# A change to a kernel

A Trainium2 kernel in raw Bass. Each change is traced through the code before it is run; then its result is given, and at the end why.

## The inputs

From the reference program:

~~~python
D_MODEL = 1024
BATCH = 1
SEQ = 512
DEPTH = 1
CONV_CH = D_MODEL
CONV_WIDTH = 31
HEAD_DIM = 64
N_Q_HEADS = 16
N_KV_HEADS = 2
GROUP = N_Q_HEADS // N_KV_HEADS
ATTN_W = N_Q_HEADS * HEAD_DIM
KV_W = N_KV_HEADS * HEAD_DIM
WINDOW = 128
BLOCK = 128
ROPE_THETA = 10000.0
PEER_HEADS = 8
N_KEYS = 128
N_EXPERTS = N_KEYS * N_KEYS
PEER_DKEY = 256
PEER_DHALF = PEER_DKEY // 2
PEER_TOPK = 16
PEER_CHUNK = 128
IN_COLS = 2 * CONV_CH + ATTN_W + 2 * KV_W + 2 * D_MODEL
EPS = 1e-6
NEG = -1e30
PLE_DIM = 256
D_FF = 2816
GLA_HEADS = 4
GLA_DK = 128
GLA_DV = 256
GLA_LOWRANK = 16
GLA_TAU = 16.0
GLA_CHUNK = 64
DSA_HEADS = 8
DSA_LATENT = 128
IDX_HEADS = 8
IDX_DIM = 64
TOPK_MAX = 256
Q_BLOCK = 128
REL_BUCKETS = 32
REL_MAX_DIST = 128
D_IN = sum(IN_SIZES)
_drawn_inputs = setup_inputs
def setup_inputs(seed=0):
    out = dict(first_inputs(seed))
    for name, value in second_inputs(seed + 1).items():
        if name != "x":
            out[name + "_2"] = value
    return out
def setup_inputs(seed=0):
    import zlib
    import numpy as np
    out = dict(_drawn_inputs(seed))
    spreads = {}
    factors = {'norm1_g': 4.358,
     'b_in': 5.183,
     'conv_b': 5.337,
     'conv_ln_g': 4.688,
     'conv_ln_b': 8.0,
     'attn_sinks': 8.0,
     'norm2_g': 5.932,
     'gla_alpha_b_2': 4.569,
     'gla_out_norm_2': 3.973,
     'ckv_norm_2': 6.699,
     'ffn2_norm_2': 3.331,
     'ple_norm_2': 6.674}
    for name, (base, spread) in spreads.items():
        noise = np.random.default_rng([zlib.crc32(name.encode()), seed]).standard_normal(out[name].shape)
        drawn = base * np.exp(spread * noise) if base else spread * noise
        out[name] = __import__('jax').numpy.asarray(drawn.astype(out[name].dtype))
    for name, factor in factors.items():
        out[name] = (out[name] * factor).astype(out[name].dtype)
    return out
~~~

## The kernel

This version passes the check below. Parts that the changes do not touch are left out, as marked.

~~~python
from contextlib import ExitStack
import numpy as np
import concourse.bass as bass
from concourse import mybir
F32 = mybir.dt.float32
BF16 = mybir.dt.bfloat16
F32R = mybir.dt.float32r
I32 = mybir.dt.int32
U32 = mybir.dt.uint32
ALU = mybir.AluOpType
ACT = mybir.ActivationFunctionType
AX = mybir.AxisListType
P = 128
S = 512
D = 1024
KT = D // P
NB = S // P
TAPS = 31
HEADS, HD = 16, 64
PH, NKEY, TOPK = 8, 128, 16
# ... lines 21 to 24 left out
GH, GDV = 4, 256
DH = 8
# ... lines 27 to 29 left out
TAKEN = -3e38
RING = 4
# ... lines 32 to 34 left out
STREAM = [
    ("glu", 16), ("q", 8), ("kv", 3), ("gates", 16), ("attn_o", 8), ("conv_out", 8), ("w_out", 8),
    ("peer_heads", 48), ("peer_u", 96), ("peer_v", 128),
    ("f1_in", 44), ("f1_out", 22),
    ("misc", 1), ("ik", 1), ("iq", 4), ("dkv", 1), ("gqk", 8), ("gv", 8), ("wide2", 32),
    ("gla_out", 8), ("dsa_out", 8), ("mix_out", 8),
    ("f2_in", 44), ("f2_out", 22), ("ple_proj", 2), ("ple_gate", 8),
]
START = {}
SLOTS = 0
# ... lines 45 to 51 stand in the diff
        for _i in range(_k):
            ORDINAL[START[_name] + _i] = len(ORDINAL)
COLS = [
    ("norm1", 8), ("b_glu", 16), ("b_q", 8), ("b_k", 2), ("b_gates", 16), ("conv_w", 8 * TAPS),
    ("conv_b", 8), ("ln_g", 8), ("ln_b", 8), ("norm2", 8), ("final1", 8), ("ffn1_n", 8),
# ... lines 57 to 65 left out
SQ = {"ident": 0, "mean": 128, "rot": 256, "iota": 384}
def tiles_of(slot):
    return slot.rearrange("p (k c) -> p k c", k=KT)
def view(ap, *dims):
    return bass.AP(tensor=ap.tensor, offset=ap.offset, ap=[ap.ap[0], *[list(d) for d in dims]])
def after(e, sem, n):
    if n > 0:
        e.wait_ge(sem, n)
def build(nc, a, out):
    ctx = ExitStack()
    def sb(c, name, shape, dt=F32):
        return c.enter_context(nc.sbuf_tensor(name, shape, dt))
    def sem(name):
        return ctx.enter_context(nc.semaphore("s_" + name))
    def sems(prefix, *names):
        return [sem(prefix + x) for x in names]
    def pair(c, shape, plain, rounded):
        with ExitStack() as here:
            x = sb(here, plain, shape, F32)
        return x, sb(c, rounded, shape, F32R)
    X = sb(ctx, "x_res", [P, KT, S])
    with ExitStack() as _a:
        H = sb(_a, "h_norm", [P, KT, S])
    with ExitStack() as _a:
        Hh = sb(_a, "h_norm_hi", [P, KT, S], F32R)
    Hl = sb(ctx, "h_low", [P, KT, S], F32R)
# ... lines 92 to 97 stand in the diff
    PS = ctx.enter_context(nc.psum_tensor("ps", [P, 8, 512], F32))
    ident = sq[:, SQ["ident"]:SQ["ident"] + P]
    mean = sq[:, SQ["mean"]:SQ["mean"] + P]
    rot = sq[:, SQ["rot"]:SQ["rot"] + P]
    iota = sq[:, SQ["iota"]:SQ["iota"] + P]
    def c_(name, i=0):
        return cst[:, COL[name] + i:COL[name] + i + 1]
    arrive = [sem(f"slot{r}") for r in range(RING)]
    slot_done = sem("slot_done")
    s_hi, s_lo = sem("slot_hi"), sem("slot_lo")
# ... lines 108 to 110 left out
    n_sq, n_mm, n_root, n_inv, n_np, n_nh, n_h = sems(
# ... lines 112 to 115 left out
    def slot(e, n):
        e.wait_ge(arrive[n % RING], 16 * (n // RING + 1))
        return ring[:, n % RING, :]
    def slot_hi(e, parts, n, buffers):
        after(e, slot_done, n - buffers + 1)
        e.wait_ge(arrive[n % RING], 16 * (n // RING + 1))
        e.activation(parts[:, n % buffers, 0, :], ring[:, n % RING, :], ACT.Copy).then_inc(s_hi, 1)
    def slot_lo(e, parts, n, buffers):
        e.wait_ge(s_hi, ORDINAL[n] + 1)
        e.tensor_tensor(parts[:, n % buffers, 1, :], ring[:, n % RING, :],
                        parts[:, n % buffers, 0, :].bitcast(F32), ALU.subtract).then_inc(s_lo, 1)
# ... lines 127 to 129 left out
    def slot_tiles(e, parts, n, buffers):
        return [tiles_of(x) for x in slot_parts(e, parts, n, buffers)]
    def product3(e, psum, w2, k, x2, start, stop):
        for v, (wv, xv) in enumerate(THREE):
            mm = e.matmul(psum, w2[wv][:, k, :], x2[xv], start=start and v == 0, stop=stop and v == 2)
        return mm
    def norm_root_act(e, i, ready=None):
        e.activation(root_warm[:, :], c_("one"), ACT.Sqrt)
        for k in range(KT):
# ... lines 139 to 141 left out
            e.activation(norm_sq[:, k % 2, :], X[:, k, :], ACT.Square).then_inc(n_sq, 1)
# ... lines 143 to 161 left out
    def norm_parts_act(e, j, high, t):
        for k in range(KT):
            e.wait_ge(n_np, KT * j + k + 1)
            e.activation(high[:, k, :], t[:, k % t.shape[1], :], ACT.Copy).then_inc(n_nh, 1)
    def norm_parts_dve(e, j, gain, high, low, t, late=1):
        for k in range(KT + late):
            if k < KT:
                normed_row(e, t[:, k % t.shape[1], :], k, gain).then_inc(n_np, 1)
            if k >= late:
                m_ = k - late
                e.wait_ge(n_nh, KT * j + m_ + 1)
                e.tensor_tensor(low[:, m_, :], t[:, m_ % t.shape[1], :],
                                high[:, m_, :].bitcast(F32), ALU.subtract).then_inc(n_h, 1)
    def stream_sp(e):
        e.dma_start(cst[:, :], a["cols"]).then_inc(s_const, 16)
        e.dma_start(X[:, :, :], a["xT"].rearrange("(k p) s -> p k s", p=P)).then_inc(s_const, 16)
# ... lines 178 to 183 stand in the diff
            if 4 <= n - START["peer_heads"] < len(BEFORE_V) + 4:
                peer_sp_out(e, n - START["peer_heads"] - 4)
    m = ExitStack()
    with ExitStack() as last:
        q_hi = sb(last, "m1_merged_hi", [P, KT, S], F32R)
# ... lines 189 to 209 stand in the diff
    osb = sb(m, "o_tokens", [P, NB, P])
    sinks = sb(m, "sinks", [P, HEADS])
    bv = sb(m, "b_v", [P, P])
# ... lines 213 to 216 left out
    m1_in, m1_pos, m1_zero, m1_ang, m1_trig = sems("m1_", "in", "positions", "zero", "angles", "trig")
    g1_gate, g1_done, q_out = sems("m1_", "glu_gate", "glu_done", "q_out")
    k_out, k_rot, k_cos, k_done, v_done = sems("m1_", "k_out", "k_rot", "k_cos", "k_done", "v_done")
# ... lines 220 to 233 stand in the diff
        for p in range(KT):
            for j in range(2):
                w2 = slot_tiles(e, w1, n_glu + 2 * p + j, 2)
                after(e, g1_done, p - 1)
# ... lines 238 to 244 stand in the diff
        for t in range(KT):
# ... lines 246 to 281 stand in the diff
                for n in range(NB):
                    mm = e.matmul(PS[:, 2 * h + n // 2, (n % 2) * 256:(n % 2) * 256 + 256],
                                  qr[:, b, n * P:(n + 1) * P], kz[:, g * 2 + h, n * P:(n + 2) * P],
# ... lines 285 to 287 left out
            for h in range(2):
                e.wait_ge(at_ex, 2 * t + h + 1)
                for c in range(2 * NB):
# ... lines 291 to 296 stand in the diff
                    for c in range(2):
# ... lines 298 to 339 stand in the diff
                    e.wait_ge(m1_merged, k + 1)
                mm = product3(e, PS[:, t % 4, :], w2, k, (q_hi[:, k, :], Q_lo[:, k, :]), k == 0,
                              k == KT - 1)
# ... lines 343 to 345 left out
    def mixer1_act(e):
        e.dma_start(rb[:, :].bitcast(I32), a["positions"].partition_broadcast(P)).then_inc(m1_pos, 16)
        e.dma_start(M[:, :, :], a["band_mask"]).then_inc(m1_in, 16)
        e.dma_start(sinks[:, :], a["sinks"].partition_broadcast(P)).then_inc(m1_in, 16)
        e.dma_start(bv[:, :], a["b_v"].partition_broadcast(P)).then_inc(m1_in, 16)
# ... lines 351 to 357 stand in the diff
        for p in range(KT):
            slot_hi(e, w1, n_glu + 2 * p + 1, 2)
            e.wait_ge(slot_done, n_glu + 2 * p + 1)
            after(e, g1_done, p - 1)
            e.activation(sig2[:, p % 2, :], PS[:, 2 * (p % 2), :], ACT.Sigmoid, bias=c_("b_glu", 2 * p))\
                .then_inc(g1_gate, 1)
            slot_hi(e, w1, n_glu + 2 * p + 2, 2)
        for t in range(KT):
            slot_hi(e, w1, n_q + t + 1, 2)
            e.wait_ge(slot_done, n_q + t + 1)
            e.activation(Q[:, t, :], PS[:, t % 4, :], ACT.Identity, bias=c_("b_q", t)).then_inc(q_out, 1)
        for j in range(2):
# ... lines 370 to 387 stand in the diff
                after(e, at_pv, 2 * t)
                bank = 0 if h else 4
# ... lines 390 to 422 stand in the diff
        e.memset(U[:, :, 0:TAPS - 1], 0.0)
        e.memset(kz[:, :, :], 0.0)
        e.memset(V[:, 0, :], 0.0).then_inc(m1_zero, 1)
        for n in range(n_g):
            slot_lo(e, w1, n, 2)
        e.wait_ge(m1_trig, 2)
# ... lines 429 to 456 stand in the diff
        e.wait_ge(m1_pos, 16)
        e.tensor_scalar(ra[:, :], rb[:, :].bitcast(I32), c_("inv_freq"), None, ALU.mult)
        for shift, dst in ((0.0, sin), (0.25, cos)):
            e.drain()
            e.tensor_scalar(dst[:, :], ra[:, :], 1.0 / TWO_PI, shift, ALU.mult, ALU.add)
            e.drain()
            e.tensor_scalar(dst[:, :], dst[:, :], MAGIC, None, ALU.add)
            e.drain()
            e.tensor_scalar(qr[:, 0, :], dst[:, :], MAGIC, None, ALU.subtract)
            e.drain()
            e.scalar_tensor_tensor(out=dst[:, :], in0=qr[:, 0, :], scalar=-6.28125, in1=ra[:, :],
                                   op0=ALU.mult, op1=ALU.add)
            for part in (-1.9350051879882812e-3, -3.01991598195675e-7):
                e.drain()
                e.scalar_tensor_tensor(out=dst[:, :], in0=qr[:, 0, :], scalar=part, in1=dst[:, :],
                                       op0=ALU.mult, op1=ALU.add)
            if shift:
                e.drain()
                e.tensor_scalar(dst[:, :], dst[:, :], TWO_PI / 4, None, ALU.add)
            e.drain()
# ... lines 477 to 501 stand in the diff
        e.wait_ge(m1_trig, 2)
        for j in range(2):
# ... lines 504 to 506 left out
            e.tensor_tensor(rb[:, :], PS[:, 4 + j, :], sin[:, :], ALU.mult)
            e.drain()
            for half in range(2):
                h = slice(64 * half, 64 * half + 64)
                e.tensor_tensor(kz[h, 2 * j + half, P:], qr[h, j, :], rb[h, :], ALU.add)\
                    .then_inc(k_done, 1)
        for g, t, b in HEAD_TILES:
            e.drain()
            e.wait_ge(at_rot, t + 1)
            e.tensor_tensor(rb[:, :], PS[:, 6, :], sin[:, :], ALU.mult)
# ... lines 517 to 522 stand in the diff
                e.scalar_tensor_tensor(
                    out=Sb[:, h, :, :].rearrange("p n k -> p (n k)"),
                    in0=PS[:, 2 * h:2 * h + 2, :].rearrange("p a b -> p (a b)"),
                    scalar=HD ** -0.5, in1=M[:, :, :].rearrange("p n k -> p (n k)"),
                    op0=ALU.mult, op1=ALU.add)
                e.drain()
                e.tensor_reduce(mx, Sb[:, h, :, :], AX.X, ALU.max)
                e.drain()
                e.tensor_scalar(nm, mx, sinks[:, 2 * t + h:2 * t + h + 1], -1.0, ALU.max, ALU.mult)
# ... lines 532 to 539 stand in the diff
                e.reciprocal(st[:, h, 5, :], st[:, h, 5, :])
                e.drain()
                e.wait_ge(at_pv, 2 * t + h + 1)
                if h == 0:
                    after(e, at_ot, t)
# ... lines 545 to 573 stand in the diff
                                   op0=ALU.mult, op1=ALU.add).then_inc(m1_added, 1)
        norm_root_dve(e, 1)
        stage_end(e, 1)
    m = ExitStack()
    p_lo = sb(m, "peer_x_lo", [P, KT, S], F32R)
    w2p = sb(m, "peer_slots", [P, 2, 2, D], F32R)
# ... lines 580 to 617 left out
    p_keys, p_ev, p_sc, p_top = sems("peer_", "keys", "evacuated", "scores", "top")
    t_gx, t_ge, t_tab, t_tt, t_tabT = sems("gate_", "shifted", "exp", "table", "turned", "table_T")
    w_hot, w_mm, w_ev = sems("w_", "one_hot", "product", "evacuated")
# ... lines 621 to 624 left out
    v_g, v_hi, v_lo, v_out, v_add = sems("v_", "gated", "gated_hi", "gated_lo", "out", "added")
# ... lines 626 to 630 left out
    TURN = UH * PH + 2
    GROUPS = S // WT
    PER = WBLK // WT
    def groups_after(j):
        first, last = TURN + 1, NKEY - 8
# ... lines 636 to 639 left out
    def peer_pe(e):
        e.wait_ge(p_keys, 16)
        for i, (kind, j) in enumerate(BEFORE_V):
# ... lines 643 to 648 left out
            w2 = slot_tiles(e, w2p, n_p + i, 2)
# ... lines 650 to 675 left out
        for j in range(NKEY):
            w2 = slot_parts(e, w2p, n_v + j, 2)
# ... lines 678 to 693 left out
    def peer_act(e):
# ... lines 695 to 698 left out
        for i, (kind, j) in enumerate(BEFORE_V):
            e.wait_ge(slot_done, n_p + i + 1)
            if kind == "q":
                after(e, p_sc, j - 1)
                e.activation(qh[:, j % 2, :], PS[:, i % 2, :], ACT.Copy).then_inc(p_ev, 1)
# ... lines 704 to 708 left out
            if kind == "u":
# ... lines 710 to 712 left out
                for g in groups_after(j):
# ... lines 714 to 717 left out
                    e.activation(view(W_out[:, b % 2, 0, g % PER * WT:], [WBLK, NKEY], [1, WT]),
                                 view(PS[:, 4 + g % 4, :], [1, NKEY], [P, WT]), ACT.Copy).then_inc(w_ev, 1)
# ... lines 720 to 725 left out
        for j in range(NKEY + 2):
            if j >= 2 and j < NKEY:
                e.wait_ge(slot_done, n_v + j - 1)
            if j < NKEY:
                e.wait_ge(v_g, j + 1)
                after(e, slot_done, n_v + j - GBUF + 1 if j >= GBUF else 0)
                e.activation(G_hi[:, j % GBUF, :], GV[:, j % GBUF, :], ACT.Copy).then_inc(v_hi, 1)
# ... lines 733 to 759 left out
    def peer_dve(e):
        norm_parts_dve(e, 1, "norm2", Hh, p_lo, p_normed)
        def top16(values, left, vals, index, n, taken=None):
# ... lines 763 to 765 left out
            for c in range(n):
                e.max_index(index[:, c, 0:8], vals[:, c, 0:8], values(c))
                ins = e.match_replace(left[:, c, :], vals[:, c, 0:8], values(c), TAKEN)
            if taken:
                ins.then_inc(taken, 1)
# ... lines 771 to 777 left out
        for h in range(PH):
            ks = slice(h * TOPK, (h + 1) * TOPK)
# ... lines 780 to 806 left out
        e.tensor_tensor(g2, g2, view(gsum[:, :], [1, NB * PH], [0, TOPK]), ALU.subtract).then_inc(t_gx, 1)
# ... lines 808 to 839 left out
        for j in range(NKEY + 1):
# ... lines 841 to 851 left out
            if j:
# ... lines 853 to 855 left out
                e.tensor_tensor(G_lo[:, i % GBUF, :], GV[:, i % GBUF, :], G_hi[:, i % GBUF, :].bitcast(F32),
                                ALU.subtract).then_inc(v_lo, 1)
        for d in range(KT):
# ... lines 859 to 862 left out
            e.tensor_tensor(X[:, d, :], PS[:, d, :], X[:, d, :], ALU.add).then_inc(v_add, 1)
# ... lines 864 to 867 left out
    f_gate, f_hidden, f_down, f_added = sems("ffn_", "gate", "hidden", "down", "added")
# ... lines 869 to 874 left out
                self.F = [sb(c, f"ffn{n}_hidden_{v}", [P, FT, S], F32R) for v in ("hi", "lo")]
# ... lines 876 to 881 left out
    def ffn_pe(e, f):
        for p in range(FT):
            for j in range(2):
                w2 = slot_tiles(e, f.parts, f.n0 + 2 * p + j, RING)
# ... lines 886 to 892 left out
        for r in range(FT):
            e.wait_ge(f.hidden, f.p0 + r + 1)
            w2 = slot_tiles(e, f.parts, f.nd + r, RING)
# ... lines 896 to 922 left out
    def ffn_dve(e, f):
# ... lines 924 to 934 left out
        for d in range(KT):
# ... lines 936 to 939 left out
            e.scalar_tensor_tensor(out=X[:, d, :], in0=PS[:, d, :], scalar=0.5, in1=X[:, d, :],
                                   op0=ALU.mult, op1=ALU.add).then_inc(f.added, 1)
# ... lines 942 to 954 left out
        att_hi = sb(last, "attended_hi", [P, KT, S], F32R)
        mg_hi = sb(last, "merged_hi", [P, KT, S], F32R)
    wide = sb(m, "wide2", [P, 32, S])
# ... lines 958 to 985 left out
    LO = [0, P, 3 * P, 6 * P, 10 * P]
    bias = sb(m, "bias_by_distance", [P, DH, S])
    qs = sb(m, "dq_static", [P, S])
    BS = sb(m, "bias_and_selection", [P, 10 * P])
    L = sb(m, "dsa_logits", [P, 10 * P])
# ... lines 991 to 999 left out
    b_mm, b_row, b_in, b_dram = sems("bias_", "product", "rows", "in", "dram")
    m2_in, m2_hd, m2_qk, m2_v, m2_decay, m2_wide = sems("m2_", "in", "evac", "qk", "v", "decay", "wide")
    c_root, c_sq, c_mm, c_nd, c_turn, c_tok = sems(
        "ckv_", "root", "square", "mean", "normed", "turned", "tokens")
    i_al, i_alo, i_ax, i_dot, i_rel, i_acc = sems(
        "ix_", "alpha", "alpha_out", "log", "dots", "relu", "sum")
    (l_b, l_d, l_e, l_q, l_k, l_s, l_p, l_el, l_kd, l_kt, l_ko, l_kv, l_st, l_o, l_or, l_on, l_ot,
     l_oo) = sems("gla_", "b", "diff", "exp", "q", "k", "scores", "picked", "el", "kd", "kdT",
                  "kd_out", "kv", "state", "o", "root", "o_norm", "oT", "o_out")
    s_bias, s_turn = sems("bias_", "tiles", "turned")
    s_silu, s_og, s_sg, s_y, s_mg, s_ad = sems(
        "m2_", "silu", "o_gated", "sigmoid", "gla_out", "merged", "added")
    (d_qs, d_bs, d_lg, d_l, d_nm, d_ex, d_nrm, d_tr, d_pt, d_pv, d_o, d_hi, d_lo) = sems(
# ... lines 1013 to 1018 left out
    def mixer2_pe(e):
# ... lines 1020 to 1041 left out
        e.matmul(PS[:, 7, :], mean, norm_sq[:, 0, :], start=True, stop=True).then_inc(c_mm, 1)
# ... lines 1043 to 1049 left out
        for x, (n, h) in enumerate(COMBOS):
            if x % 3 == 0:
                t = x // 3
                w2 = slot_tiles(e, w3, n_qk + t, 2)
# ... lines 1054 to 1068 left out
        for c in range(2):
            for kp in range(4):
                n_ = n_gv + 4 * c + kp
                w2 = [x.rearrange("p (k c) -> p k c", k=2) for x in slot_parts(e, w3, n_, 2)]
# ... lines 1073 to 1155 left out
        for t in range(KT):
            w2 = slot_tiles(e, w3b, n_do + t, 2)
# ... lines 1158 to 1164 left out
        for t in range(KT):
            w2 = slot_tiles(e, w3b, n_mo + t, 2)
# ... lines 1167 to 1176 left out
    def mixer2_act(e):
# ... lines 1178 to 1184 left out
        e.activation(gaT, PS[0:16, 0, :], ACT.Copy).then_inc(m2_hd, 1)
        e.activation(iw[:, :, :].rearrange("p n h -> p (n h)"), PS[:, 1, 0:32], ACT.Copy,
                     scale=8 ** -0.5).then_inc(m2_hd, 1)
        for j, dst in enumerate([ikT] + [iqT[:, t, :] for t in range(4)] + [ckvT[:, :]]):
            e.wait_ge(slot_done, nh + j + 2)
            e.activation(dst, PS[:, 2 + j, :], ACT.Copy).then_inc(m2_hd, 1)
        e.wait_ge(m2_hd, 8)
        e.activation(norm_sq[:, 0, :], ckvT[:, :], ACT.Square).then_inc(c_sq, 1)
        e.wait_ge(c_mm, 1)
        e.activation(norm_r[:, :], PS[:, 7, :], ACT.Sqrt, scale=float(KT), bias=c_("eps")).then_inc(c_root, 1)
        for h in range(GH):
            e.wait_ge(i_al, h + 1)
            ins = e.activation(la[:, h, :], PS[:, h, :], ACT.Identity, bias=c_("alpha_b", h))
        ins.then_inc(i_alo, 1)
        slot_hi(e, w3, n_qk, 2)
        e.wait_ge(b_mm, 1)
        for j in range(2):
            e.activation(rows_[:, j * 320:(j + 1) * 320], PS[0:DH, 4 + j, 0:320], ACT.Copy).then_inc(b_row, 1)
# ... lines 1203 to 1223 left out
        e.activation(ex, ex, ACT.Ln, bias=c_("one")).then_inc(i_ax, 1)
# ... lines 1225 to 1265 left out
        for h in range(DH):
            e.wait_ge(d_nm, h + 1)
            for n in range(NB):
                seg = L[:, LO[n]:LO[n + 1]]
                ins = e.activation(seg, seg, ACT.Exp, bias=dst_[:, 0, n:n + 1], accum_out=dst_[:, 1, n:n + 1])
# ... lines 1271 to 1284 left out
    def mixer2_pool(e):
# ... lines 1286 to 1295 left out
        def low(t):
# ... lines 1297 to 1299 left out
        for h in range(DH):
# ... lines 1301 to 1305 left out
            for n in range(NB):
                ins = e.tensor_tensor(BS[:, LO[n]:LO[n + 1]], bias[:, h, 384 - n * P:512],
# ... lines 1308 to 1315 left out
    def mixer2_dve(e):
# ... lines 1317 to 1337 left out
        for _ in range(SEL // 8):
# ... lines 1339 to 1358 left out
        for h in range(GH):
# ... lines 1360 to 1400 left out
            for n in range(1, NB - 1):
                e.drain()
                ins = e.scalar_tensor_tensor(
# ... lines 1404 to 1409 left out
            for n in range(NB):
                ins = e.tensor_scalar(ot[:, n, :], PS[:, 4 + n // 2, (n % 2) * GDV:(n % 2 + 1) * GDV],
# ... lines 1412 to 1424 left out
        for h in range(DH):
# ... lines 1426 to 1428 left out
            for n in range(NB):
                ins = e.scalar_tensor_tensor(
# ... lines 1431 to 1434 left out
            for n in range(NB):
                ins = e.tensor_reduce(dst_[:, 0, n:n + 1], L[:, LO[n]:LO[n + 1]], AX.X, ALU.max, negate=True)
# ... lines 1437 to 1441 left out
            for n in range(NB):
                seg = L[:, LO[n]:LO[n + 1]]
                ins = e.tensor_scalar(seg, seg, dst_[:, 2, n:n + 1], None, ALU.mult)
# ... lines 1445 to 1474 left out
    def ple_pe(e):
# ... lines 1476 to 1486 left out
        for t in range(KT):
            w2 = slot_tiles(e, w4, npg + t, RING)
# ... lines 1489 to 1523 left out
    with nc.Block() as block:
        @block.sync
        def _(e):
# ... lines 1527 to 1531 left out
        def _(e):
# ... lines 1533 to 1539 left out
        def _(e):
# ... lines 1541 to 1547 left out
        def _(e):
# ... lines 1549 to 1555 left out
        def _(e):
# ... lines 1557 to 1568 left out
def stream_parts(i):
    w_in = i["w_in"][0]
    val, gate, q, k, v, gates = (w_in[:, s:e] for s, e in (
# ... lines 1572 to 1575 left out
    yield "gates", tiles(gates)
# ... lines 1577 to 1584 left out
def stream_parts2(i):
# ... lines 1586 to 1590 left out
    at = np.cumsum([0, 512, 512, 1024, 1024, 16, 1024, 128, 512, 64, 8, 2048])
    gq, gk, gv, gr, ga, dq, dkv, iq, ik, iw, gates = (w[:, s:e] for s, e in zip(at[:-1], at[1:]))
    yield "misc", tiles(np.concatenate([ga, iw, np.zeros((D, P - 24), np.float32)], 1))
    yield "ik", tiles(np.concatenate([ik, ik], 1))
    yield "iq", tiles(iq)
    yield "dkv", tiles(dkv)
    yield "gqk", np.stack([tiles(gq), tiles(gk)], 1).reshape(8, P, D)
    yield "gv", gv.reshape(4, 2, P, 2, 512).transpose(3, 0, 2, 1, 4).reshape(8, P, D)
    yield "wide2", tiles(np.concatenate([gates, gr, dq], 1))
    yield "gla_out", tiles(i["gla_w_out_2"][0])
# ... lines 1601 to 1614 left out
def lay_out(i):
# ... lines 1616 to 1626 left out
    squares = np.concatenate([np.eye(P), np.full((P, P), 1.0 / D), rot,
# ... lines 1628 to 1672 left out
~~~

## The check

Each version is built for the chip and then run in the instruction-level simulator with its race detector on. The run must end, and the outputs must be finite and agree with the reference within bounds. A version can fail by a data race, a semaphore race, a deadlock, NaN or inf, wrong values, a read of memory that it has not written, or a refusal by the build. The simulator fills memory that was never written with NaN and refuses most reads of bytes that still belong to an earlier tile.

## Change 1, to the kernel above

~~~diff
--- before.py
+++ after.py
@@ -45,7 +45,7 @@
 for _name, _k in STREAM:
     START[_name] = SLOTS
     SLOTS += _k
-WHOLE = {"gates", "misc", "ik", "iq", "dkv", "wide2", "gla_out", "ple_proj"}
+WHOLE = {"misc", "ik", "iq", "dkv", "wide2", "gla_out", "ple_proj"}
 ORDINAL = {}
 for _name, _k in STREAM:
     if _name not in WHOLE:
@@ -92,6 +92,8 @@
     ring = sb(ctx, "ring", [P, RING, D])
     cst = sb(ctx, "cst", [P, NCOLS])
     sq = sb(ctx, "squares_const", [P, 512])
+    with ExitStack() as _a:
+        z_b = sb(_a, "m1_attn_hi_b", [P, 3, S], F32R)
     norm_sq = sb(ctx, "norm_sq", [P, 2, S])
     norm_r = sb(ctx, "norm_r", [P, S])
     root_warm = sb(ctx, "root_warm", [P, 1])
@@ -178,6 +180,9 @@
         e.dma_start(sq[:, :], a["squares"]).then_inc(s_const, 16)
         for n in range(SLOTS):
             after(e, slot_done, n - RING + 1)
+            if n == n_co + 4:
+                e.wait_ge(m1_gated, KT)
+                e.dma_start(X[:, :, :], a["xT"].rearrange("(k p) s -> p k s", p=P)).then_inc(m1_back, 16)
             if START["peer_v"] <= n < START["f1_in"]:
                 peer_sp_back(e, n - START["peer_v"])
             e.dma_start(ring[:, n % RING, :], a["stream"][n]).then_inc(arrive[n % RING], 16)
@@ -189,21 +194,19 @@
     U = sb(m, "conv_in", [P, KT, TAPS - 1 + S])
     Y, Y_lo = pair(m, [P, KT, S], "conv_out", "conv_out_lo")
     Q, Q_lo = pair(m, [P, KT, S], "q_raw", "m1_merged_lo")
+    xl = sb(m, "m1_x_lo", [P, KT, S], F32R)
+    w1 = sb(m, "m1_slots", [P, 2, 2, D], F32R)
+    G = sb(m, "gates", [P, KT, S])
+    z_a = sb(m, "m1_attn_hi_a", [P, 3, S], F32R)
     with ExitStack() as last:
-        O_lo = sb(last, "attn_lo", [P, KT, S], F32R)
-    with ExitStack() as first:
-        xh, xl = [sb(first, "m1_x_" + v, [P, KT, S], F32R) for v in ("hi", "lo")]
-        w1 = sb(first, "m1_slots", [P, 2, 2, D], F32R)
-    O = sb(m, "attn_T", [P, KT, S])
-    G = sb(m, "gates", [P, 2 * KT, S])
-    with ExitStack() as last:
-        w1b = sb(last, "m1_last_slots", [P, 2, 2, D], F32R)
-        z_hi = sb(last, "m1_rhs_hi", [P, KT, S], F32R)
+        y_hi = sb(last, "m1_conv_hi", [P, KT, S], F32R)
     kz = sb(m, "k_padded", [P, 4, P + S])
     V = sb(m, "v_tokens", [P, NB + 1, P])
     cos, sin = sb(m, "cos", [P, S]), sb(m, "sin", [P, S])
     M = sb(m, "band_mask", [P, NB, 2 * P])
     qr = sb(m, "q_roped", [P, 2, S])
+    with ExitStack() as last:
+        z_c = sb(last, "m1_attn_hi_c", [P, 2, S], F32R)
     Sb = sb(m, "scores", [P, 2, NB, 2 * P])
     pT = sb(m, "probs_T", [P, 2, 2 * NB, P])
     ra, rb = sb(m, "rope_a", [P, S]), sb(m, "rope_b", [P, S])
@@ -220,14 +223,28 @@
     (at_rot, at_cos, at_qr, at_sc, at_max, at_ex, at_tr, at_pt, at_pv, at_on, at_ot, at_oe,
      at_gate) = sems("at_", "rot", "qcos", "qr", "scores", "max", "exp", "trans", "probsT", "pv",
                      "norm", "oT", "o_out", "gate")
-    m1_ao, m1_gated, m1_sg, m1_zh, m1_zl, m1_merged, m1_added = sems(
-        "m1_", "attn_out", "attn_gated", "sigmoid", "rhs_hi", "rhs_lo", "merged", "added")
-    ln_in, ln_mu, ln_xc, ln_sq, ln_mm, ln_root, ln_g, ln_silu = sems(
-        "ln_", "in", "mean", "centred", "square", "var", "root", "scaled", "silu")
+    m1_gated, m1_sg, m1_zh, m1_zl, m1_sum, m1_sh, m1_merged, m1_added, m1_back = sems(
+        "m1_", "attn_gated", "sigmoid", "rhs_hi", "rhs_lo", "sum", "sum_hi", "merged", "added", "x_back")
+    ln_in, ln_mu, ln_xc, ln_sq, ln_sum, ln_mm, ln_root, ln_g, ln_silu = sems(
+        "ln_", "in", "mean", "centred", "square", "squares", "var", "root", "scaled", "silu")
     n_glu, n_q, n_kv, n_g = START["glu"], START["q"], START["kv"], START["gates"]
     n_ao, n_co, n_wo = START["attn_o"], START["conv_out"], START["w_out"]
-    EARLY = 9
+    z_hi = [z_a[:, t, :] for t in range(3)] + [z_b[:, t, :] for t in range(3)] + [z_c[:, t, :] for t in range(2)]
     HEAD_TILES = [(t // 4, t, t % 2) for t in range(KT)]
+    BESIDE_GLU, BESIDE_Q, AFTER_ROPE, AFTER_MAX = 11, 50, 5, 10
+    def tap_order():
+        order, done = [], [0] * KT
+        def some(n, tiles_in):
+            for _ in range(n):
+                c = min(range(tiles_in), key=lambda x: done[x])
+                if done[c] < TAPS:
+                    order.append((c, done[c]))
+                    done[c] += 1
+        for p in range(KT):
+            some(BESIDE_GLU, p + 1)
+        some(KT * TAPS, KT)
+        return order
+    TAP_ORDER = tap_order()
     def mixer1_pe(e):
         e.wait_ge(s_const, CONST_IN)
         norm_root_pe(e, 0)
@@ -238,7 +255,7 @@
                 for k in range(KT):
                     if p == 0 and j == 0:
                         e.wait_ge(n_h, k + 1)
-                    mm = product3(e, PS[:, 2 * (p % 2) + j, :], w2, k, (xh[:, k, :], xl[:, k, :]),
+                    mm = product3(e, PS[:, 2 * (p % 2) + j, :], w2, k, (Hh[:, k, :], xl[:, k, :]),
                                   k == 0, k == KT - 1)
                 mm.then_inc(slot_done, 1)
         e.wait_ge(g1_done, KT)
@@ -246,36 +263,43 @@
             w2 = slot_tiles(e, w1, n_q + t, 2)
             after(e, q_out, t - 3)
             for k in range(KT):
-                mm = product3(e, PS[:, t % 4, :], w2, k, (xh[:, k, :], xl[:, k, :]), k == 0, k == KT - 1)
+                mm = product3(e, PS[:, t % 4, :], w2, k, (Hh[:, k, :], xl[:, k, :]), k == 0, k == KT - 1)
             mm.then_inc(slot_done, 1)
         e.wait_ge(q_out, KT)
         for j in range(2):
             w2 = slot_tiles(e, w1, n_kv + j, 2)
             for k in range(KT):
-                mm = product3(e, PS[:, j, :], w2, k, (xh[:, k, :], xl[:, k, :]), k == 0, k == KT - 1)
+                mm = product3(e, PS[:, j, :], w2, k, (Hh[:, k, :], xl[:, k, :]), k == 0, k == KT - 1)
             mm.then_inc(slot_done, 1)
         w2 = slot_tiles(e, w1, n_kv + 2, 2)
         for n in range(NB):
             for k in range(KT):
                 for y, (wv, xv) in enumerate(THREE):
-                    mm = e.matmul(PS[:, 2, n * P:(n + 1) * P], (xh, xl)[xv][:, k, n * P:(n + 1) * P],
+                    mm = e.matmul(PS[:, 2, n * P:(n + 1) * P], (Hh, xl)[xv][:, k, n * P:(n + 1) * P],
                                   w2[wv][:, k, :], start=k == 0 and y == 0, stop=k == KT - 1 and y == 2)
         mm.then_inc(slot_done, 1)
         for j in range(2):
             e.wait_ge(k_out, j + 1)
             e.matmul(PS[:, 4 + j, :], rot, k_raw[:, j, :], start=True, stop=True).then_inc(k_rot, 1)
-        e.wait_ge(v_done, 1)
-        e.wait_ge(k_done, 4)
         def gate_gemm(t, j):
-            w = tiles_of(slot(e, n_g + 2 * t + j))
+            w2 = slot_tiles(e, w1, n_g + 2 * t + j, 2)
             after(e, at_gate, 2 * t + j)
             for k in range(KT):
-                mm = e.matmul(PS[:, 7, :], w[:, k, :], H[:, k, :], start=k == 0, stop=k == KT - 1)
+                mm = product3(e, PS[:, 7, :], w2, k, (Hh[:, k, :], xl[:, k, :]), k == 0, k == KT - 1)
             mm.then_inc(slot_done, 1)
+        def o_turn(t):
+            e.wait_ge(at_on, 2 * t + 2)
+            for n in range(NB):
+                mm = e.transpose(PS[:, 2, n * P:(n + 1) * P], osb[:, n, :], ident)
+            mm.then_inc(at_ot, 1)
         for g, t, b in HEAD_TILES:
-            after(e, at_on, 2 * t)
+            after(e, at_on, 2 * t - 1)
             e.matmul(PS[:, 6, :], rot, Q[:, t, :], start=True, stop=True).then_inc(at_rot, 1)
             gate_gemm(t, 0)
+            if t:
+                o_turn(t - 1)
+            else:
+                e.wait_ge(k_done, 4)
             e.wait_ge(at_qr, t + 1)
             for h in range(2):
                 after(e, at_oe if h else at_pt, t if h else 2 * t)
@@ -291,6 +315,8 @@
                     mm = e.transpose(PS[:, (0 if h else 4) + c // 4, (c % 4) * P:(c % 4 + 1) * P],
                                      Sb[:, h, c // 2, (c % 2) * P:(c % 2 + 1) * P], ident)
                 mm.then_inc(at_tr, 1)
+            if t == 0:
+                e.wait_ge(v_done, 1)
             for h in range(2):
                 e.wait_ge(at_pt, 2 * t + h + 1)
                 for n in range(NB):
@@ -298,42 +324,42 @@
                         mm = e.matmul(PS[:, 3 if h else 6, n * HD:(n + 1) * HD], pT[:, h, 2 * n + c, :],
                                       V[:, n + c, g * HD:(g + 1) * HD], start=c == 0, stop=c == 1)
                 mm.then_inc(at_pv, 1)
-            e.wait_ge(at_on, 2 * t + 2)
-            for n in range(NB):
-                mm = e.transpose(PS[:, 2, n * P:(n + 1) * P], osb[:, n, :], ident)
-            mm.then_inc(at_ot, 1)
-        e.wait_ge(at_gate, 2 * KT)
-        e.wait_ge(at_oe, KT)
-        for t in range(KT):
-            w2 = slot_tiles(e, w1b, n_ao + t, 2)
-            after(e, m1_ao, t - 3)
-            for k in range(KT):
+        def attn_out(t, ks):
+            w2 = slot_tiles(e, w1, n_ao + t, 2)
+            for k in ks:
                 if t == 0:
                     e.wait_ge(m1_zl, k + 1)
-                mm = product3(e, PS[:, t % 4, :], w2, k, (z_hi[:, k, :], O_lo[:, k, :]), k == 0,
+                mm = product3(e, PS[:, t % 4, :], w2, k, (z_hi[k], Q_lo[:, k, :]), k == 0,
                               k == KT - 1)
-            mm.then_inc(slot_done, 1)
-        e.wait_ge(ln_in, 1)
-        for c in range(KT):
-            mm = e.matmul(PS[:, 5, :], mean, Y[:, c, :], start=c == 0, stop=c == KT - 1)
-        mm.then_inc(ln_mu, 1)
-        for c in range(KT):
-            e.wait_ge(ln_sq, c + 1)
-            e.matmul(PS[:, 6, :], mean, norm_sq[:, c % 2, :], start=c == 0, stop=c == KT - 1)\
-                .then_inc(ln_mm, 1)
-        e.wait_ge(m1_ao, KT)
-        for t in range(KT):
-            w2 = slot_tiles(e, w1b, n_co + t, 2)
+            if k == KT - 1:
+                mm.then_inc(slot_done, 1)
+        attn_out(0, range(KT - 1))
+        o_turn(KT - 1)
+        attn_out(1, range(KT - 1))
+        attn_out(0, range(KT - 1, KT))
+        attn_out(1, range(KT - 1, KT))
+        e.wait_ge(at_oe, KT)
+        for t in range(2, KT):
+            after(e, m1_gated, t - 3)
+            attn_out(t, range(KT))
+            if t == 2:
+                e.wait_ge(ln_in, 1)
+                e.matmul(PS[:, 5, :], mean, ra[:, :], start=True, stop=True).then_inc(ln_mu, 1)
+            if t == 5:
+                e.wait_ge(ln_sum, KT)
+                e.matmul(PS[:, 6, :], mean, rb[:, :], start=True, stop=True).then_inc(ln_mm, 1)
+        e.wait_ge(m1_gated, KT)
+        for t in range(KT):
+            w2 = slot_tiles(e, w1, n_co + t, 2)
             after(e, m1_merged, t - 3)
             for k in range(KT):
                 if t == 0:
                     e.wait_ge(m1_zl, KT + k + 1)
-                mm = product3(e, PS[:, t % 4, :], w2, k, (z_hi[:, k, :], Y_lo[:, k, :]), k == 0,
+                mm = product3(e, PS[:, t % 4, :], w2, k, (y_hi[:, k, :], Y_lo[:, k, :]), k == 0,
                               k == KT - 1)
             mm.then_inc(slot_done, 1)
         for t in range(KT):
-            w2 = slot_tiles(e, w1b, n_wo + t, 2)
-            e.wait_ge(m1_merged, min(t + 5, KT))
+            w2 = slot_tiles(e, w1, n_wo + t, 2)
             after(e, m1_added, t - 3)
             for k in range(KT):
                 if t == 0:
@@ -351,7 +377,7 @@
         e.wait_ge(s_const, CONST_IN)
         norm_root_act(e, 0)
         slot_hi(e, w1, 0, 2)
-        norm_parts_act(e, 0, xh, H)
+        norm_parts_act(e, 0, Hh, Y)
         for n, dst in enumerate((sin, cos)):
             e.wait_ge(m1_ang, n + 1)
             e.activation(dst[:, :], dst[:, :], ACT.Sin).then_inc(m1_trig, 1)
@@ -370,18 +396,32 @@
             slot_hi(e, w1, n_kv + j + 1, 2)
             e.wait_ge(slot_done, n_kv + j + 1)
             e.activation(k_raw[:, j, :], PS[:, j, :], ACT.Identity, bias=c_("b_k", j)).then_inc(k_out, 1)
+        for j in range(2):
+            slot_hi(e, w1, n_g + j, 2)
         def gate(t, j):
             e.wait_ge(slot_done, n_g + 2 * t + j + 1)
-            e.activation(G[:, 2 * t + j, :], PS[:, 7, :], ACT.Identity, bias=c_("b_gates", 2 * t + j))\
-                .then_inc(at_gate, 1)
+            i = 2 * t + j
+            e.activation(G[:, i, :] if i < KT else X[:, i - KT, :], PS[:, 7, :], ACT.Identity,
+                         bias=c_("b_gates", i)).then_inc(at_gate, 1)
+            slot_hi(e, w1, n_g + i + 2, 2)
+        def attended(t):
+            e.wait_ge(at_ot, t + 1)
+            e.activation(Q[:, t, :], PS[:, 2, :], ACT.Copy).then_inc(at_oe, 1)
+        def attended_hi(t):
+            e.wait_ge(at_oe, t + 1)
+            e.activation(z_hi[t], Q[:, t, :], ACT.Copy).then_inc(m1_zh, 1)
         for g, t, b in HEAD_TILES:
             gate(t, 0)
+            if t:
+                attended(t - 1)
             for h in range(2):
                 e.wait_ge(at_max, 2 * t + h + 1)
                 for n in range(NB):
                     e.activation(Sb[:, h, n, :], Sb[:, h, n, :], ACT.Exp, bias=st[:, h, 1, n:n + 1],
                                  accum_out=st[:, h, 3, n:n + 1])
                 e.activation(st[:, h, 4, :], st[:, h, 2, :], ACT.Exp).then_inc(at_ex, 1)
+            if 0 < t < KT - 1:
+                attended_hi(t - 1)
             gate(t, 1)
             for h in range(2):
                 e.wait_ge(at_tr, 2 * t + h + 1)
@@ -390,33 +430,41 @@
                 e.activation(pT[:, h, :, :].rearrange("p c k -> p (c k)"),
                              PS[:, bank:bank + 2, :].rearrange("p a b -> p (a b)"), ACT.Copy)\
                     .then_inc(at_pt, 1)
-            e.wait_ge(at_ot, t + 1)
-            e.activation(O[:, t, :], PS[:, 2, :], ACT.Copy).then_inc(at_oe, 1)
-        e.drain()
-        slot_hi(e, w1b, n_ao, 2)
-        for t in range(KT):
-            e.activation(z_hi[:, t, :], O[:, t, :], ACT.Copy).then_inc(m1_zh, 1)
-        slot_hi(e, w1b, n_ao + 1, 2)
-        for t in range(2 * KT):
+        attended_hi(KT - 2)
+        attended(KT - 1)
+        attended_hi(KT - 1)
+        e.wait_ge(at_gate, 2 * KT)
+        for t in range(KT):
+            e.activation(X[:, t, :], X[:, t, :], ACT.Sigmoid).then_inc(m1_sg, 1)
+        for n in range(2, 4):
+            slot_hi(e, w1, n_ao + n, 2)
+        for t in range(KT):
             e.activation(G[:, t, :], G[:, t, :], ACT.Sigmoid).then_inc(m1_sg, 1)
-        for t in range(KT):
-            if t:
-                slot_hi(e, w1b, n_ao + t + 1, 2)
-            e.wait_ge(slot_done, n_ao + t + 1)
-            e.activation(H[:, t, :], PS[:, t % 4, :], ACT.Copy).then_inc(m1_ao, 1)
+        slot_hi(e, w1, n_ao + 4, 2)
         for c in range(KT):
             e.wait_ge(ln_xc, c + 1)
-            after(e, ln_mm, c - 1)
-            e.activation(norm_sq[:, c % 2, :], Y[:, c, :], ACT.Square).then_inc(ln_sq, 1)
-        e.wait_ge(ln_mm, KT)
+            after(e, ln_sum, c - 1)
+            e.activation(qr[:, c % 2, :], Y[:, c, :], ACT.Square).then_inc(ln_sq, 1)
+            if c == 3:
+                slot_hi(e, w1, n_ao + 5, 2)
+        slot_hi(e, w1, n_ao + 6, 2)
+        e.wait_ge(ln_mm, 1)
         e.activation(ra[:, :], PS[:, 6, :], ACT.Sqrt, bias=c_("eps")).then_inc(ln_root, 1)
+        slot_hi(e, w1, n_ao + 7, 2)
         for c in range(KT):
             e.wait_ge(ln_g, c + 1)
             e.activation(Y[:, c, :], Y[:, c, :], ACT.Silu, bias=c_("ln_b", c)).then_inc(ln_silu, 1)
             e.wait_ge(ln_silu, c + 1)
-            e.activation(z_hi[:, c, :], Y[:, c, :], ACT.Copy).then_inc(m1_zh, 1)
-        for n in range(n_co + 1, n_wo + KT):
-            slot_hi(e, w1b, n, 2)
+            e.activation(y_hi[:, c, :], Y[:, c, :], ACT.Copy).then_inc(m1_zh, 1)
+            if c == 3:
+                slot_hi(e, w1, n_co, 2)
+        slot_hi(e, w1, n_co + 1, 2)
+        for t in range(KT):
+            slot_hi(e, w1, n_co + t + 2, 2)
+            e.wait_ge(m1_sum, t + 1)
+            e.activation(q_hi[:, t, :], Q[:, t, :], ACT.Copy).then_inc(m1_sh, 1)
+        for n in range(n_wo + 2, n_wo + KT):
+            slot_hi(e, w1, n, 2)
         norm_root_act(e, 1, (m1_added, 0))
         stage_end(e, 1)
     def mixer1_pool(e):
@@ -429,28 +477,28 @@
         for j in range(2):
             e.wait_ge(k_out, j + 1)
             e.tensor_tensor(qr[:, j, :], k_raw[:, j, :], cos[:, :], ALU.mult).then_inc(k_cos, 1)
-        e.wait_ge(k_done, 4)
-        for t in range(KT):
+        slot_lo(e, w1, n_g, 2)
+        def cosine(t):
             after(e, at_qr, t)
             e.tensor_tensor(ra[:, :], Q[:, t, :], cos[:, :], ALU.mult).then_inc(at_cos, 1)
-        def rest(t, src, low, n):
-            e.wait_ge(m1_zh, n + t + 1)
-            e.tensor_tensor(low[:, t, :], src[:, t, :], z_hi[:, t, :].bitcast(F32), ALU.subtract)\
+        def attended_lo(t):
+            e.wait_ge(m1_zh, t + 1)
+            e.tensor_tensor(Q_lo[:, t, :], Q[:, t, :], z_hi[t].bitcast(F32), ALU.subtract)\
                 .then_inc(m1_zl, 1)
-        slot_lo(e, w1b, n_ao, 2)
-        for t in range(KT):
-            rest(t, O, O_lo, 0)
-        slot_lo(e, w1b, n_ao + 1, 2)
-        e.wait_ge(m1_sg, 2 * KT)
-        for t in range(KT):
-            if t:
-                slot_lo(e, w1b, n_ao + t + 1, 2)
-            e.wait_ge(m1_ao, t + 1)
-            e.tensor_tensor(H[:, t, :], H[:, t, :], G[:, t + KT, :], ALU.mult).then_inc(m1_gated, 1)
-        for t in range(KT):
-            rest(t, Y, Y_lo, KT)
-        for n in range(n_co + 1, n_wo + KT):
-            slot_lo(e, w1b, n, 2)
+        e.wait_ge(k_done, 4)
+        cosine(0)
+        slot_lo(e, w1, n_g + 1, 2)
+        for t in range(KT):
+            if t + 1 < KT:
+                cosine(t + 1)
+            slot_lo(e, w1, n_g + 2 * t + 2, 2)
+            if 0 < t < KT - 1:
+                attended_lo(t - 1)
+            slot_lo(e, w1, n_g + 2 * t + 3, 2)
+        attended_lo(KT - 2)
+        attended_lo(KT - 1)
+        for n in range(n_ao + 2, n_wo + KT):
+            slot_lo(e, w1, n, 2)
         stage_end(e, 1)
     def mixer1_dve(e):
         e.wait_ge(s_const, CONST_IN)
@@ -477,25 +525,33 @@
             e.tensor_scalar(dst[:, :], dst[:, :], 3.1415925, -3.1415925, ALU.min, ALU.max)\
                 .then_inc(m1_ang, 1)
         norm_root_dve(e, 0)
-        norm_parts_dve(e, 0, "norm1", xh, xl, H)
+        norm_parts_dve(e, 0, "norm1", Hh, xl, Y)
         e.wait_ge(m1_in, 48)
         e.wait_ge(m1_zero, 1)
+        at = 0
+        def taps(at, n):
+            fresh = set()
+            for c, w in TAP_ORDER[at:at + n]:
+                if c in fresh or at == 0 or not fresh:
+                    e.drain()
+                    fresh = set()
+                fresh.add(c)
+                if w == 0:
+                    e.tensor_scalar(Y[:, c, :], U[:, c, 0:S], c_("conv_w", c), c_("conv_b", c), ALU.mult,
+                                    ALU.add)
+                else:
+                    e.scalar_tensor_tensor(out=Y[:, c, :], in0=U[:, c, w:w + S],
+                                           scalar=c_("conv_w", w * KT + c), in1=Y[:, c, :],
+                                           op0=ALU.mult, op1=ALU.add)
+            return at + n
         for p in range(KT):
             e.wait_ge(slot_done, n_glu + 2 * p + 2)
             e.wait_ge(g1_gate, p + 1)
             e.scalar_tensor_tensor(out=U[:, p, TAPS - 1:], in0=PS[:, 2 * (p % 2) + 1, :],
                                    scalar=c_("b_glu", 2 * p + 1), in1=sig2[:, p % 2, :], op0=ALU.add,
                                    op1=ALU.mult).then_inc(g1_done, 1)
-        def tap(w):
-            e.drain()
-            for c in range(KT):
-                e.scalar_tensor_tensor(out=Y[:, c, :], in0=U[:, c, w:w + S], scalar=c_("conv_w", w * KT + c),
-                                       in1=Y[:, c, :], op0=ALU.mult, op1=ALU.add)
-        e.drain()
-        for c in range(KT):
-            e.tensor_scalar(Y[:, c, :], U[:, c, 0:S], c_("conv_w", c), c_("conv_b", c), ALU.mult, ALU.add)
-        for w in range(1, 1 + EARLY):
-            tap(w)
+            at = taps(at, BESIDE_GLU)
+        at = taps(at, BESIDE_Q)
         e.wait_ge(slot_done, n_kv + 3)
         e.tensor_tensor(V[:, 1:, :], PS[:, 2, :].rearrange("p (n c) -> p n c", n=NB),
                         view(bv[:, :], [0, NB], [1, P]), ALU.add).then_inc(v_done, 1)
@@ -517,6 +573,7 @@
             e.drain()
             e.wait_ge(at_cos, t + 1)
             e.tensor_tensor(qr[:, b, :], ra[:, :], rb[:, :], ALU.add).then_inc(at_qr, 1)
+            at = taps(at, AFTER_ROPE)
             for h in range(2):
                 e.wait_ge(at_sc, 2 * t + h + 1)
                 mx, nm, ds = st[:, h, 0, :], st[:, h, 1, :], st[:, h, 2, :]
@@ -532,8 +589,9 @@
                 e.drain()
                 e.tensor_scalar(ds, nm, sinks[:, 2 * t + h:2 * t + h + 1], None, ALU.add)\
                     .then_inc(at_max, 1)
+            at = taps(at, AFTER_MAX)
             for h in range(2):
-                tap(2 * t + h + 1 + EARLY)
+                e.drain()
                 e.wait_ge(at_ex, 2 * t + h + 1)
                 e.tensor_tensor(st[:, h, 5, :], st[:, h, 3, :], st[:, h, 4, :], ALU.add)
                 e.drain()
@@ -545,29 +603,62 @@
                 e.tensor_tensor(osb[:, :, h * HD:(h + 1) * HD],
                                 PS[:, 3 if h else 6, 0:NB * HD].rearrange("p (n c) -> p n c", n=NB),
                                 view(st[:, h, 5, :], [1, NB], [0, HD]), ALU.mult).then_inc(at_on, 1)
-        for w in range(2 * KT + 1 + EARLY, TAPS):
-            tap(w)
-        e.drain().then_inc(ln_in, 1)
+        taps(at, len(TAP_ORDER) - at)
+        e.drain()
+        e.tensor_tensor(ra[:, :], Y[:, 0, :], Y[:, 1, :], ALU.add)
+        for c in range(2, KT):
+            e.drain()
+            ins = e.tensor_tensor(ra[:, :], ra[:, :], Y[:, c, :], ALU.add)
+        ins.then_inc(ln_in, 1)
+        def gate_attended(t):
+            e.wait_ge(slot_done, n_ao + t + 1)
+            e.wait_ge(m1_sg, t + 1)
+            e.tensor_tensor(H[:, t, :], PS[:, t % 4, :], X[:, t, :], ALU.mult).then_inc(m1_gated, 1)
+        def square_sum(c):
+            e.wait_ge(ln_sq, c + 1)
+            if c:
+                e.drain()
+                return e.tensor_tensor(rb[:, :], rb[:, :], qr[:, c % 2, :], ALU.add)
+            return e.tensor_copy(rb[:, :], qr[:, 0, :])
+        gate_attended(0)
+        gate_attended(1)
         e.wait_ge(ln_mu, 1)
         for c in range(KT):
             e.tensor_tensor(Y[:, c, :], Y[:, c, :], PS[:, 5, :], ALU.subtract).then_inc(ln_xc, 1)
+            if c == 3:
+                gate_attended(2)
+            if c:
+                square_sum(c - 1).then_inc(ln_sum, 1)
+        square_sum(KT - 1).then_inc(ln_sum, 1)
+        for t in range(3, 6):
+            gate_attended(t)
         e.wait_ge(ln_root, 1)
         e.reciprocal(ra[:, :], ra[:, :])
-        e.drain()
+        gate_attended(6)
+        e.drain()
+        def conv_lo(c):
+            e.wait_ge(m1_zh, KT + c + 1)
+            e.tensor_tensor(Y_lo[:, c, :], Y[:, c, :], y_hi[:, c, :].bitcast(F32), ALU.subtract)\
+                .then_inc(m1_zl, 1)
         for c in range(KT):
             e.scalar_tensor_tensor(out=Y[:, c, :], in0=Y[:, c, :], scalar=c_("ln_g", c), in1=ra[:, :],
                                    op0=ALU.mult, op1=ALU.mult).then_inc(ln_g, 1)
+            if c >= 2:
+                conv_lo(c - 2)
+            if c == 3:
+                gate_attended(7)
+        for c in range(KT - 2, KT):
+            conv_lo(c)
+        e.wait_ge(m1_sg, 2 * KT)
         for t in range(KT):
             e.wait_ge(slot_done, n_co + t + 1)
             e.tensor_tensor(G[:, t, :], PS[:, t % 4, :], G[:, t, :], ALU.mult)
             e.drain()
-            e.wait_ge(m1_gated, t + 1)
-            e.tensor_tensor(Q[:, t, :], G[:, t, :], H[:, t, :], ALU.add)
-            e.drain()
-            e.tensor_copy(q_hi[:, t, :], Q[:, t, :])
-            e.drain()
+            e.tensor_tensor(Q[:, t, :], G[:, t, :], H[:, t, :], ALU.add).then_inc(m1_sum, 1)
+            e.wait_ge(m1_sh, t + 1)
             e.tensor_tensor(Q_lo[:, t, :], Q[:, t, :], q_hi[:, t, :].bitcast(F32), ALU.subtract)\
                 .then_inc(m1_merged, 1)
+        e.wait_ge(m1_back, 16)
         for t in range(KT):
             e.wait_ge(slot_done, n_wo + t + 1)
             e.scalar_tensor_tensor(out=X[:, t, :], in0=PS[:, t % 4, :], scalar=1.0, in1=X[:, t, :],
~~~

### Trace

1. Hunks in order.
 - `WHOLE` loses "gates", so ordinals shift.
 - `z_b` [P,3,S] is laid where `norm_sq` and `norm_r` follow.
 - SP reloads X at `n == n_co + 4`, with new `m1_back`.
 - Layout: `xl`, `w1`, `G` (8 rows) and `z_a` are permanent. `y_hi` lies over kz/V/cos/sin and `z_c` over Sb. `xh`, `O`, `O_lo`, `w1b` go.
 - Semaphores `m1_sum`, `m1_sh`, `m1_back`, `ln_sum` are new; `m1_ao` goes.
 - `TAP_ORDER` is added.
 - PE: Hh replaces xh; gates use three products; `o_turn` is delayed; attn_out 0 and 1 are split; ra/rb feed the LN means; the `min(t + 5, KT)` wait is removed.
 - ACT: norm scratch is Y; the upper eight gates go into X; `attended`, `attended_hi`; squares go to qr; it writes q_hi.
 - Pool: `cosine`, `attended_lo`, low slots.
 - DVE: `taps`, `gate_attended`, `square_sum`, `conv_lo`, merge.

2. Space. Floats per partition: X, Hl, ring 12288; sq, norms, warm 2049; U, Y, Q 4336+4096+4096=12528; xl, w1, G, z_a 4096·3+1536=13824; kz through bv 2560+640+1024+1024+1024+2048+2048+1024+512+16+128=12048. The sum is 52737, or 210948 bytes. The Trainium skill puts usable SBUF at about 208 KiB, which leaves about 470 floats. The printed part of `COLS` takes 346 and st at least 24. The rest of COLS and the lines making k_raw and sig2 are left out. Separate k_raw and sig2 of about 2048 floats would already have overfilled the old layout (51201+2048+370), so they must share space. The total cannot be completed; the growth is 6 KiB, the margin small. Left as a residual risk.

3. Slot order. ACT's `slot_hi` runs glu, q, kv up to n_kv+2, then n_g, n_g+1, then n_g+i+2 for i=0..15, ending at n_g+17 = n_ao+1. Next come n_ao+2, +3, +4, +5, +6, +7, n_co, n_co+1, n_co+t+2 up to n_wo+1, and n_wo+2..+7. No gap, no repeat. Pool: `range(n_g)`, n_g, n_g+1, n_g+2t+2 and +3 to n_ao+1, then n_ao+2 to the end. The ordinals agree.

4. Does the attention loop deadlock? Trip t=0: Pool does `slot_lo(n_g)` before waiting k_done, so gate (0,0) proceeds. Middle t=3: PE rot waits at_on 5 (bank 6 read by PV h=0 of tile 2), then gate (3,0), which needs Pool's slot n_g+6 from its trip 2, behind `cosine(3)` waiting at_qr 3. DVE gave that in tile 2. `o_turn(2)` waits at_on 6; ACT's `attended(2)` gives at_oe 3, which scores h=1 awaits, so bank 2 is not overwritten early. Pool's `attended_lo(t-1)` needs m1_zh t, issued by ACT before gate(t,1). Last trip: `attended_hi(6)` comes after the at_pt copies. The chain moves.

5. `v_done` and `k_done` waits moved. Before the first scores PE still has k_done 4 and at_qr; V's read of bank 2 precedes both on DVE with a drain between. V itself is read by PV, after `e.wait_ge(v_done, 1)`. Closed.

6. Aliases.
 - z_b: norm 0 is finished; the next norm_sq write waits m1_added.
 - z_c equals Sb's h=0 half (1024 floats). `attended_hi(6)` is issued after ACT's wait at_tr 16, so the last transposes have read Sb.
 - y_hi (4096 floats) covers kz, V, cos and 384 floats of sin. ACT writes it after ln_mm, past all those readers.
 - Q and Q_lo share bytes. `attended(t)` writes Q after at_ot, hence after rot and cosine of t; `attended_lo` subtracts in place.
 - Hh shares H's bytes: `gate_attended` writes H after slot_done n_ao+1, so all gate products have read Hh.
 - q_hi over U: written after m1_sum, all taps being done.

7. X as a buffer. Gates i≥8 write X at t≥4, after norm 0. Sigmoid gives m1_sg, DVE reads, m1_gated reaches 8, and only then SP issues the DMA; DVE waits m1_back 16. Can SP's wait at n_co+4 starve `gate_attended(7)`? That needs slot n_ao+7, already issued. No.

8. Split attn_out. Banks 0 and 1 last held h=1 transposes, and PE waited at_pt 16. Products k=0..6 need m1_zl 7, from Pool without `o_turn(7)`. Then `o_turn(7)` in bank 2, at_oe, z_hi[7], m1_zl 8, k=7. Both slots sit in the two buffers; n_ao+2 needs slot_done n_ao+1. Banks for t=4 wait m1_gated 1. No cycle.

9. LN. ln_in follows tap and sum with drains. ACT's square c waits ln_sum c-1, so qr[c%2] has been consumed. PE attn_out(5) needs slot n_ao+5, loaded at c==3; then ln_sum 8 and ln_mm. DVE's `gate_attended(3..5)` needs slot_done n_ao+6 and holds nothing PE awaits in that stretch except m1_gated, whose values 1 and 2 come earlier. attn_out(6) needs m1_gated 3, given at c==3. Sqrt overwrites ra after bank 5's matmul. It moves.

10. Taps: 8·31=248. 11·8+50=138, plus 15 per tile reaches 258; slices truncate, and the final `TAP_ORDER[258:248]` is empty. Tap c ≤ p only, so U[p] is written. A repeated c triggers a drain, and each nonempty call starts with one. Tap w==0 comes first per channel. Complete.

11. m1_zl is raised by Pool (8) and DVE (8). `conv_lo` waits m1_zh 9, which hangs on ln_mm, which PE gives after it has seen m1_zl 8. Ordered.

12. Removed `min(t + 5, KT)` wait: can w_out(0) start bank 0 with m1_merged only 4, while DVE still reads conv 4 there? `slot_tiles(n_wo)` needs the high half of n_wo; ACT issues that at its t=6, after waiting m1_sum 6. That add in DVE's t=5 comes after its reads of banks 0 and 1, drains included. The body of `slot_parts` is left out, but it must await the parts. From k=7 on m1_merged is 8, covering banks 2 and 3. Closed.

13. Operand check: Pool's additions stay in SBUF; DVE's products take one PSUM input; matmuls pair F32R with F32R, and ra/rb as F32 with F32 `mean`.

14. Nothing certain was found. The riskiest access is w_out(0)'s first write of bank 0, closed by `e.wait_ge(m1_sum, t + 1)` ahead of `slot_hi(e, w1, n_co + t + 2, 2)`. The tight space total stays the chief doubt. The forecast is a pass.

Verdict before the run: it passes the check (chance of passing: 81 in 100).

### Result

The version passed the check. It also gave the right result on a Trainium2 chip.

## Why change 1 passed

A near version read memory that it had not written, or went out of bounds:

~~~text
RuntimeError: Attempt to read data for sbuf tensor k_padded (id: 27) accessed memory that's potentially conflicting with
  - m1_attn_hi (line 77, 
~~~

From that version to this one (the hunks that bear on the fault; 5 others are left out):

~~~diff
--- before.py
+++ after.py
@@ -93,4 +93,6 @@
     cst = sb(ctx, "cst", [P, NCOLS])
     sq = sb(ctx, "squares_const", [P, 512])
+    with ExitStack() as _a:
+        z_b = sb(_a, "m1_attn_hi_b", [P, 3, S], F32R)
     norm_sq = sb(ctx, "norm_sq", [P, 2, S])
     norm_r = sb(ctx, "norm_r", [P, S])
@@ -196,6 +198,6 @@
     w1 = sb(m, "m1_slots", [P, 2, 2, D], F32R)
     G = sb(m, "gates", [P, KT, S])
+    z_a = sb(m, "m1_attn_hi_a", [P, 3, S], F32R)
     with ExitStack() as last:
-        z_hi = sb(last, "m1_attn_hi", [P, KT, S], F32R)
         y_hi = sb(last, "m1_conv_hi", [P, KT, S], F32R)
     kz = sb(m, "k_padded", [P, 4, P + S])
@@ -204,4 +206,6 @@
     M = sb(m, "band_mask", [P, NB, 2 * P])
     qr = sb(m, "q_roped", [P, 2, S])
+    with ExitStack() as last:
+        z_c = sb(last, "m1_attn_hi_c", [P, 2, S], F32R)
     Sb = sb(m, "scores", [P, 2, NB, 2 * P])
     pT = sb(m, "probs_T", [P, 2, 2 * NB, P])
@@ -226,4 +230,5 @@
     n_glu, n_q, n_kv, n_g = START["glu"], START["q"], START["kv"], START["gates"]
     n_ao, n_co, n_wo = START["attn_o"], START["conv_out"], START["w_out"]
+    z_hi = [z_a[:, t, :] for t in range(3)] + [z_b[:, t, :] for t in range(3)] + [z_c[:, t, :] for t in range(2)]
     HEAD_TILES = [(t // 4, t, t % 2) for t in range(KT)]
     BESIDE_GLU, BESIDE_Q, AFTER_ROPE, AFTER_MAX = 11, 50, 5, 10
@@ -404,5 +410,5 @@
         def attended_hi(t):
             e.wait_ge(at_oe, t + 1)
-            e.activation(z_hi[:, t, :], Q[:, t, :], ACT.Copy).then_inc(m1_zh, 1)
+            e.activation(z_hi[t], Q[:, t, :], ACT.Copy).then_inc(m1_zh, 1)
         for g, t, b in HEAD_TILES:
             gate(t, 0)
@@ -415,5 +421,5 @@
                                  accum_out=st[:, h, 3, n:n + 1])
                 e.activation(st[:, h, 4, :], st[:, h, 2, :], ACT.Exp).then_inc(at_ex, 1)
-            if t:
+            if 0 < t < KT - 1:
                 attended_hi(t - 1)
             gate(t, 1)
@@ -425,4 +431,5 @@
                              PS[:, bank:bank + 2, :].rearrange("p a b -> p (a b)"), ACT.Copy)\
                     .then_inc(at_pt, 1)
+        attended_hi(KT - 2)
         attended(KT - 1)
         attended_hi(KT - 1)
@@ -438,5 +445,5 @@
             e.wait_ge(ln_xc, c + 1)
             after(e, ln_sum, c - 1)
-            e.activation(norm_sq[:, c % 2, :], Y[:, c, :], ACT.Square).then_inc(ln_sq, 1)
+            e.activation(qr[:, c % 2, :], Y[:, c, :], ACT.Square).then_inc(ln_sq, 1)
             if c == 3:
                 slot_hi(e, w1, n_ao + 5, 2)
@@ -611,6 +619,6 @@
             if c:
                 e.drain()
-                return e.tensor_tensor(rb[:, :], rb[:, :], norm_sq[:, c % 2, :], ALU.add)
-            return e.tensor_copy(rb[:, :], norm_sq[:, 0, :])
+                return e.tensor_tensor(rb[:, :], rb[:, :], qr[:, c % 2, :], ALU.add)
+            return e.tensor_copy(rb[:, :], qr[:, 0, :])
         gate_attended(0)
         gate_attended(1)
~~~

The place most open to breakage is where the high parts of the attention output, not yet gated, live while attention still runs. They need eight [P, S] rows from tile 1 on, when `kz`, `V`, `cos` and `sin` are all live.

The near version put them in one tile, `z_hi = sb(last, "m1_attn_hi", ...)`, laid over `kz`. `kz` is 4·640 = 2560 floats, so rows 0 to 4 fall on it. ACT's `attended_hi(0)` in tile 1 writes row 0, and a later score matmul (likely tile 2) reads `kz`. The message names this pair: a read of `k_padded` conflicting with `m1_attn_hi`.

Here `z_a` has its own bytes. `z_b` takes `norm_sq` and `norm_r` (1024 + 512 floats, exactly three rows), idle after norm 0 because the LN squares now go to `qr`. `z_c` takes the h=0 half of `Sb`. Its first write, `attended_hi(KT - 2)`, stands after the loop, so after ACT's wait for `at_tr` 16, when the last transposes have read `Sb`. Only `y_hi` now lies over `kz` (in the near version it followed the 4096 floats of `z_hi`), and it is written after `ln_mm`.

The rule comes from the check and the message: bytes may be reused only after the last read of the old data in them.

The trace in hindsight. The forecast was right. Step 6 decided it: it follows the aliases of the new buffers to their last readers, including `z_c` after "ACT's wait at_tr 16" and `y_hi` past `kz`. Step 9 adds that the squares use `qr`, which leaves `z_b` alone. No step's conclusion is false, but step 4 misstates one access: PV h=0 writes bank 6, and it is DVE's normalising product, which raises `at_on`, that reads it; the wait covers that read. Step 2 could not complete the space total, and the part of step 12 on `slot_parts` rested on a body left out. The pass settles the build's space doubt and shows no fault in the simulator on the w_out bank reuse; the chip's result was right as well.

To carry over. When buffers are overlaid so that a producer can start earlier, find for each row of each new name its first write and the last other read of the old data in the bytes beneath it, and check that a wait or an explicit drain on the writing engine covers that read.
